# A change to a kernel

A Trainium2 kernel in raw Bass. Each change is traced through the code before it is run; then its result is given, and at the end why.

## The inputs

From the reference program:

~~~python
D_MODEL = 1024
BATCH = 1
SEQ = 512
DEPTH = 1
N_META = 16
D_CONV_GRP = D_MODEL
CONV_WIDTH = 3
CONV_HEADS = 8
SSD_HEADS = 16
SSD_HEAD_DIM = 64
D_SSD = SSD_HEADS * SSD_HEAD_DIM
SSD_GROUPS = 4
D_STATE = 128
SSD_CONV = 4
CHUNK = 128
D_MIX = D_CONV_GRP + D_SSD
SSD_XBC = D_SSD + 2 * SSD_GROUPS * D_STATE
D_IN_PROJ = 3 * D_CONV_GRP + D_SSD + SSD_XBC + SSD_HEADS
N_EXPERTS = 32
TOP_K = 4
D_FF = D_MODEL
SWIGLU_ALPHA = 1.702
SWIGLU_LIMIT = 7.0
MOE_BLOCK = 128
EPS = 1e-5
kernel_name = "hymba_conv_ssd_moe_layer"
_drawn_inputs = setup_inputs
def setup_inputs(seed: int = 0) -> dict:
    key = jax.random.key(seed)
    ks = jax.random.split(key, 24)
    f32 = jnp.float32
    nrm = lambda k, shp, s: jax.random.normal(k, shp, f32) * s
    dt = jnp.exp(jax.random.uniform(ks[9], (DEPTH, SSD_HEADS), f32)
                 * (jnp.log(0.1) - jnp.log(0.001)) + jnp.log(0.001))
    return {
        "x": nrm(ks[0], (BATCH, SEQ, D_MODEL), 1.0),
        "meta_tokens": nrm(ks[1], (N_META, D_MODEL), 1.0),
        "norm_mix_w": 1.0 + nrm(ks[2], (DEPTH, D_MODEL), 0.02),
        "w_in": nrm(ks[3], (DEPTH, D_MODEL, D_IN_PROJ), D_MODEL ** -0.5),
        "conv_short_w": nrm(ks[4], (DEPTH, CONV_WIDTH, D_CONV_GRP), CONV_WIDTH ** -0.5),
        "conv_norm_w": 1.0 + nrm(ks[5], (DEPTH, D_CONV_GRP), 0.02),
        "ssd_conv_w": nrm(ks[6], (DEPTH, SSD_CONV, SSD_XBC), SSD_CONV ** -0.5),
        "ssd_conv_b": nrm(ks[7], (DEPTH, SSD_XBC), 0.01),
        "ssd_dt_bias": dt + jnp.log(-jnp.expm1(-dt)),
        "ssd_a_log": jnp.log(jax.random.uniform(ks[8], (DEPTH, SSD_HEADS), f32, 1.0, 16.0)),
        "ssd_d": 1.0 + nrm(ks[10], (DEPTH, SSD_HEADS), 0.1),
        "ssd_norm_w": 1.0 + nrm(ks[11], (DEPTH, D_SSD), 0.02),
        "w_out": nrm(ks[12], (DEPTH, D_MIX, D_MODEL), D_MIX ** -0.5),
        "norm_ffn_w": 1.0 + nrm(ks[13], (DEPTH, D_MODEL), 0.02),
        "router_w": nrm(ks[14], (DEPTH, D_MODEL, N_EXPERTS), D_MODEL ** -0.5),
        "router_b": nrm(ks[15], (DEPTH, N_EXPERTS), 0.01),
        "w_gate_up": nrm(ks[16], (DEPTH, N_EXPERTS, D_MODEL, 2 * D_FF), D_MODEL ** -0.5),
        "b_gate_up": nrm(ks[17], (DEPTH, N_EXPERTS, 2 * D_FF), 0.01),
        "w_down": nrm(ks[18], (DEPTH, N_EXPERTS, D_FF, D_MODEL), D_FF ** -0.5),
        "b_down": nrm(ks[19], (DEPTH, N_EXPERTS, D_MODEL), 0.01),
        "norm_final_w": 1.0 + nrm(ks[20], (D_MODEL,), 0.02),
    }
def setup_inputs(seed=0):
    import zlib
    import numpy as np
    out = dict(_drawn_inputs(seed))
    spreads = {}
    factors = {'b_gate_up': 8.0, 'b_down': 8.0, 'norm_final_w': 2.946}
    for name, (base, spread) in spreads.items():
        noise = np.random.default_rng([zlib.crc32(name.encode()), seed]).standard_normal(out[name].shape)
        drawn = base * np.exp(spread * noise) if base else spread * noise
        out[name] = __import__('jax').numpy.asarray(drawn.astype(out[name].dtype))
    for name, factor in factors.items():
        out[name] = (out[name] * factor).astype(out[name].dtype)
    return out
~~~

## The kernel

This version passes the check below. Parts that the changes do not touch are left out, as marked.

~~~python
from contextlib import ExitStack
import numpy as np
import concourse.bass as bass
from concourse import mybir
F32 = mybir.dt.float32
F32R = mybir.dt.float32r
BF16 = mybir.dt.bfloat16
I32 = mybir.dt.int32
U32 = mybir.dt.uint32
ALU = mybir.AluOpType
ACT = mybir.ActivationFunctionType
AX_X = mybir.AxisListType.X
ds = bass.ds
P = 128
D = 1024
KC = D // P
META = 16
SEQ = 512
LEN = META + SEQ
TT = SEQ // P
# ... lines 21 to 23 left out
XBC_TILES = 16
EXPERTS, TOPK = 32, 4
EPS = 1e-5
ALPHA, LIMIT = 1.702, 7.0
BLOCK = 96
# ... lines 29 to 35 left out
LANES, LANE = 4, 32
GRANULES = BLOCK // LANE
QUARTER = D // LANES
FF_LANE = D // LANES
FF_BLOCKS = FF_LANE // LANE
SLOTS = 6
HALF = LEN // 2
CHALF = (SEQ + 4) // 2
# ... lines 44 to 51 stand in the diff
class Steps:
    def __init__(self, eng, sem):
        self.eng, self.sem, self.before, self.n = eng, sem, 0, 0
    def done(self, ins):
        ins.then_inc(self.sem, 1)
        self.n += 1
    def settled(self):
        self.eng.wait_ge(self.sem, self.before + self.n)
    def enter(self, i, per):
        self.start, self.per = self.before + self.n, per
        self.before, self.n = i * per + self.start, 0
    def leave(self, times):
        assert self.n == self.per, (self.n, self.per)
        self.before, self.n = self.start + self.per * times, 0
def build(nc, xT_d, xrow_d, par_d, wdt_d, win_d, wout_d, rows_d, rw_d, rb_d, moe_d, bgu_d, bd_d, out_d):
    ctx = ExitStack()
    with ctx:
        def sem(name):
            return ctx.enter_context(nc.semaphore(name))
# ... lines 71 to 76 left out
        yk_d = nc.dram_tensor("expert_rows", [TOPK * SEQ, D], F32).ap()
# ... lines 78 to 83 left out
        late_a = sb("reg_a", [P, XBC_TILES * LEN])
# ... lines 85 to 107 left out
        def view(region, at, *shape):
            n = int(np.prod(shape))
            v = region[:, at:at + n]
            if len(shape) == 2:
                v = v.rearrange("p (a b) -> p a b", a=shape[0])
            if len(shape) == 3:
                v = v.rearrange("p (a b c) -> p a b c", a=shape[0], b=shape[1])
            return v
# ... lines 116 to 142 left out
        h2 = view(late_a, 0, TT, D)
        w_ffn, w_fin = view(reg_k, 0, D), view(reg_k, D, D)
        x_res = view(reg_x, 0, 2, D)
        n2b = view(reg_b, 0, 2, D)
        n2T = view(reg_v, 0, KC, P)
# ... lines 148 to 160 stand in the diff
            return view(ring_r, WOUT_SLOT[r] * PIECE, PIECE)
        def y_hi(t):
# ... lines 163 to 165 left out
        def y_lo(t):
            return view(vcs_r, (2 + t) * SEQ, SEQ)
# ... lines 168 to 175 stand in the diff
        flag = view(late_a, 4928, EXPERTS, BLOCKS_MAX - 1)
        cum = view(late_a, 5120, EXPERTS * (BLOCKS_MAX - 1))
        hit = view(late_a, 5312, EXPERTS * (BLOCKS_MAX - 1))
        hit2 = view(late_a, 5504, EXPERTS * (BLOCKS_MAX - 1))
        gm = view(late_a, 5696, TT, EXPERTS)
        xg = view(moe_f, 5120, GRANULES, QUARTER)
        y_sb = view(moe_f, 1024, GRANULES, QUARTER)
        xT = view(moe_f, 1792, KC, BLOCK)
        glu, up, sig = (view(moe_f, 2560 + n * FF_BLOCKS * BLOCK, FF_BLOCKS, BLOCK) for n in range(3))
# ... lines 185 to 190 stand in the diff
        def yk(m, hf):
            return slot(GU - DN + 2 * m + hf).rearrange("p (k d) -> p k d", k=2)
        y_last = view(moe_f, 6656, D)
        last_gate = view(late_a, 6336, TT, P)
# ... lines 195 to 197 left out
        o_sb = [view(r, n * D, D) for r in (reg_b, reg_x) for n in range(2)]
        par = sb("par", [P, PAR_W])
        wdt = view(reg_x, 0, KC * LANE)
# ... lines 201 to 203 left out
        ident = sb("ident", [P, P])
# ... lines 205 to 220 left out
        gates = sb("gates", [P, TT * TOPK])
        small = sb("small", [P, 8])
        cnt = sb("cnt", [P, EXPERTS])
# ... lines 224 to 230 left out
        idx_next = sb("idx_next", [P, GRANULES * 2], I32)
        idx_kept = [sb(f"idx_kept{n}", [P, GRANULES * 2], I32) for n in range(2)]
# ... lines 233 to 238 stand in the diff
        extra_in = [sem("extra_in0"), sem("extra_in1"), sem("extra_in2")]
# ... lines 240 to 261 left out
        x_res_in, out_done, h2_ready, h2_ss, n2_ready, n2_out = (
            [sem("x_res_in0"), sem("x_res_in1")], sem("out_done"), sem("h2_ready"), sem("h2_ss"), sem("n2_ready"),
# ... lines 264 to 266 left out
            sem("out_hi_ready"), sem("out_lo_ready"), sem("y_hi_ready"), sem("y_lo_ready"))
# ... lines 268 to 274 stand in the diff
            sem("rank_done"), sem("pos_ready"), sem("table_out"), sem("list_ready"), sem("list_out"), sem("list_in"))
# ... lines 276 to 284 left out
        yk_in, o_sum, o_ms, o_ready, out_out = (
            [[sem(f"yk_in{n}_{hf}") for n in range(TT)] for hf in range(2)], sem("o_sum"), sem("o_ms"), sem("o_ready"), sem("out_out"))
# ... lines 287 to 306 left out
        def col(name, at, n=1):
            return par[:, ds(PAR[name] + at, n)]
# ... lines 309 to 312 left out
        def _(sp):
            for n in range(4):
                sp.dma_start(nT[:, 2 * n:2 * n + 2, :], xT_d[:, 2 * n:2 * n + 2, :]).then_inc(xT_in[n], 16)
                if n == 0:
                    sp.dma_start(par[:, :], par_d).then_inc(par_in, 16)
            sp.dma_start(slot(0)[:, 0:KC * 256], win_d[0]).then_inc(w_in[0], 16)
            sp.dma_start(slot(1)[:, 0:KC * 256], win_d[1]).then_inc(w_in[1], 16)
            sp.dma_start(wdt, wdt_d).then_inc(par_in, 16)
# ... lines 321 to 325 left out
            with sp.Fori(1, A_ITER) as i:
                for s in range(2):
                    hold(wl_ready, i * A_TILES - 1 + s)
                    sp.dma_start(slot(s)[:, 0:KC * 256], win_d[ds(2 * i + s, 1)]).then_inc(w_in[s], 16)
            def second(i, waits):
                for s in range(3):
# ... lines 332 to 335 left out
                    sp.dma_start(slot(s)[:, 0:KC * 256], win_d[ds(8 + 3 * i + s, 1)]).then_inc(w_in[s], 16)
# ... lines 337 to 348 left out
            for s in range(4):
                if s < 3:
                    sp.wait_ge(wl_ready, WT_B + B_TILES * (TT - 1) + 4 + s)
                sp.dma_start(slot(s)[:, 0:KC * 256], win_d[8 + 3 * TT + s]).then_inc(w_in[s], 16)
            sp.wait_ge(y_done, TT)
            def wout(r, s):
                sp.dma_start(slot(s)[:, 0:2 * D], wout_d[r]).then_inc(w_in[s], 16)
# ... lines 356 to 370 left out
            for q in range(2):
                sp.dma_start(slot(q), moe_d[0, q]).then_inc(w_in[q], 16)
            for m in range(TT):
                if m == TT - 1:
                    for n in range(4):
                        sp.wait_ge(wout_used, 5 + n)
                        for q in (2 + n, SLOTS + n):
                            sp.dma_start(slot(q), moe_d[0, q]).then_inc(w_in[q], 16)
                    for q in range(SLOTS + 4, PIECES):
                        sp.dma_start(slot(q), moe_d[0, q]).then_inc(w_in[q], 16)
                    sp.dma_start(bias, bgu_d).then_inc(bias_in, 16)
                    sp.dma_start(y_last[BLOCK:P, :], bd_d).then_inc(bd_in, 16)
# ... lines 383 to 385 left out
                sp.wait_ge(n2_ready, m + 1)
                sp.dma_start(n2_d[m * P:(m + 1) * P, :], n2b[:, m % 2, :]).then_inc(n2_out[m % 2], 16)
# ... lines 388 to 399 left out
            def gate_up(j, e, first=0):
                for q in range(first, GU):
                    hold(gu_used, j * GU + (q + 1 - GU))
                    sp.dma_start(slot(q), piece_of(e, q)).then_inc(w_in[q], 16)
# ... lines 404 to 430 left out
            for m in range(TT):
                rows = yk_d.rearrange("(t k) d -> t k d", k=TOPK)[m * P:(m + 1) * P]
                for hf in range(2):
                    sp.dma_start(yk(m, hf), rows[:, 2 * hf:2 * hf + 2, :]).then_inc(yk_in[hf][m], 16)
            for m in range(TT - 1):
                sp.wait_ge(o_ready, m + 1)
                sp.dma_start(out_d[m * P:(m + 1) * P, :], o_sb[m]).then_inc(out_out, 16)
            for hf in range(2):
                c = slice(hf * 512, (hf + 1) * 512)
                sp.wait_ge(o_ready, TT + hf)
                sp.dma_start(out_d[(TT - 1) * P:, c], o_sb[TT - 1][:, c]).then_inc(out_out, 16)
            sp.wait_ge(out_out, 16 * (TT + 1))
        @block.gpsimd
        def _(pool):
# ... lines 445 to 468 left out
            g.iota(v3[:, :, :, 0], pattern=[[P * LANES, TT], [0, TOPK]], base=0, channel_multiplier=LANES).then_inc(consts, 1)
            g.iota(v3[:, :, :, 1], pattern=[[P * TOPK * LANES, TT], [LANES, TOPK]], base=0, channel_multiplier=TOPK * LANES).then_inc(consts, 1)
# ... lines 471 to 505 left out
            pool.wait_ge(table_out, 16 * TT * TOPK)
# ... lines 507 to 510 left out
            def list_rows(base):
                for l in range(LANES):
                    pool.dma_start(idx_raw[l * LANE:(l + 1) * LANE, :],
                                   table_d[ds(base, BLOCK), :].rearrange("(r g) t -> r (g t)", g=GRANULES)).then_inc(idx_in, 16)
            def lane_rows():
                return g.tensor_tensor(idx_next[:, :], idx_raw[:, :], lane_off[:, :], ALU.add)
            def gather():
                for n in range(GRANULES):
                    g.indirect_dma_start(out=xg[:, n, :], out_offset=None, in_=n2_parts,
                                         in_offset=bass.IndirectOffsetOnAxis(
                                             ap=idx_next[:, 2 * n:2 * n + 1].bitcast(U32), axis=0),
                                         bounds_check=SEQ * LANES - 1, oob_is_err=False).then_inc(x_in, 16)
            def scatter():
                for n in range(GRANULES):
                    g.indirect_dma_start(out=yk_parts, in_=y_sb[:, n, :], in_offset=None,
                                         out_offset=bass.IndirectOffsetOnAxis(
                                             ap=idx_now[:, 2 * n + 1:2 * n + 2].bitcast(U32), axis=0),
                                         bounds_check=TOPK * SEQ * LANES - 1, oob_is_err=False).then_inc(y_out, 16)
            def move_rows(to, of):
                g.tensor_copy(to[:, :], of[:, :]).then_inc(idx_moved, 1)
            mid1, mid2 = idx_kept
            list_rows(2 * CAPACITY)
            pool.wait_ge(lane_ready, LANES)
            pool.wait_ge(idx_in, 16 * LANES)
# ... lines 535 to 539 left out
            pool.wait_ge(idx_in, 2 * 16 * LANES)
            g.tensor_tensor(idx_now[:, :], idx_raw[:, :], lane_off[:, :], ALU.add).then_inc(idx_moved, 1)
            pool.wait_ge(idx_moved, 3)
            list_rows(CAPACITY)
            pool.wait_ge(idx_in, 3 * 16 * LANES)
            g.tensor_tensor(mid1[:, :], idx_raw[:, :], lane_off[:, :], ALU.add).then_inc(idx_moved, 1)
# ... lines 546 to 549 left out
            pool.wait_ge(x_in, 16 * GRANULES)
            pool.wait_ge(idx_in, 4 * 16 * LANES)
# ... lines 552 to 558 stand in the diff
            pool.wait_ge(slot_iota_ready, 2 + GRANULES)
# ... lines 560 to 578 left out
        def _(act):
# ... lines 580 to 591 left out
            def split(n, done, s, t, here=None):
                if here is not None:
                    act.wait_ge(w_in[s], here)
                if done is not None:
                    act.wait_ge(tile_done, done)
                a.copy(w_hi[:, n % 2, :], slot(s)[:, t * KC * P:(t + 1) * KC * P]).then_inc(wh_ready, 1)
            split(0, None, 0, 0, 16)
            split(1, None, 1, 0, 16)
            for c in range(KC):
                act.wait_ge(norm_ready, c + 1)
                a.copy(n_hi[:, c, :], nT[:, c, :]).then_inc(nh_ready, 1)
# ... lines 603 to 638 left out
            a.copy(b_tok[0:META, :, :].rearrange("p g n -> p (g n)"), bank[0:META, 6, :]).then_inc(meta_b, 1)
            with act.Fori(0, TT) as i:
# ... lines 641 to 656 left out
                a.copy(b_tok.rearrange("p g n -> p (g n)"), bank[:, 6, :]).then_inc(b_ready, 1)
# ... lines 658 to 677 left out
            def out_high(r):
                act.wait_ge(w_in[WOUT_SLOT[r]], 16 * WOUT_USE[r])
# ... lines 680 to 682 left out
                a.copy(out_hi(r), slot(WOUT_SLOT[r])).then_inc(out_hi_ready, 1)
            def y_high(t):
# ... lines 685 to 691 left out
                a.copy(y_hi(t), y_tile(t)).then_inc(y_hi_ready, 1)
# ... lines 693 to 732 left out
            def root(m, between=None):
                act.wait_ge(h2_ready, m + 1)
                a.activation(junk, h2[:, m, :], ACT.Square, accum_out=small[:, m:m + 1]).then_inc(h2_ss, 1)
# ... lines 736 to 738 left out
                a.activation(small[:, m:m + 1], small[:, m:m + 1], ACT.Sqrt).then_inc(rs_root, 1)
# ... lines 740 to 745 left out
            def route(m, turned=False):
# ... lines 747 to 750 left out
                a.copy(lane_sums, bank[:, 2 * m, 0:P]).then_inc(part_ready, 1)
                act.wait_ge(top_ready, m + 1)
                a.activation(gates[:, m * TOPK:(m + 1) * TOPK], top[:, 0:TOPK], ACT.Exp, bias=small[:, 4:5],
                             accum_out=small[:, 5:6]).then_inc(gate_e, 1)
            for m in range(TT - 1):
                root(m)
                route(m)
# ... lines 758 to 769 stand in the diff
            def sigmoid(j):
                act.wait_ge(glu_ready, j + 1)
                a.activation(sig, glu, ACT.Sigmoid, scale=ALPHA).then_inc(sig_ready, 1)
            def evict(j):
# ... lines 774 to 776 left out
                a.copy(y_sb.rearrange("p g x -> p (g x)"), y[:, 0:GRANULES * QUARTER]).then_inc(y_ready, 1)
# ... lines 778 to 788 left out
            a.activation(small[:, 7:8], ones[:, 0:1], ACT.Sqrt).then_inc(rs_root, 1)
            for m in range(TT):
                act.wait_ge(o_sum, m + 1)
                a.activation(junk, o_sb[m], ACT.Square, accum_out=small[:, m:m + 1]).then_inc(h2_ss, 1)
                act.wait_ge(o_ms, m + 1)
                a.activation(small[:, m:m + 1], small[:, m:m + 1], ACT.Sqrt).then_inc(rs_root, 1)
        @block.vector
        def _(dve):
# ... lines 797 to 799 left out
            def rooted(base=None):
                roots[0] += 1
                dve.wait_ge(rs_root, roots[0] if base is None else base)
# ... lines 803 to 841 left out
            steps.done(v.tensor_scalar(dt_raw_t, bank[:, 4, 0:P + META], col("dt_bias", 0), None, ALU.add))
# ... lines 843 to 852 left out
            for lo, hi in ((0, P), (P, P + META)):
                v.tensor_tensor_scan(acs_t[:, lo:hi], ones[:, 0:hi - lo], da_t[:, lo:hi], 0.0,
                                     ALU.mult, ALU.add).then_inc(acs_ready, 1)
# ... lines 856 to 866 left out
            v.tensor_copy(dtk[0:META, 3 * P:], bank[0:META, 7, 3 * P:3 * (P + LANE)]).then_inc(dtk_ready, 1)
# ... lines 868 to 870 left out
            v.tensor_tensor(xw[0:META, :, :], bank[0:META, 4:6, :].rearrange("p a (h d) -> p (a h) d", d=HD),
                            dtk[0:META, 3 * P + LANE:3 * P + LANE + HEADS].unsqueeze(2).to_broadcast([META, HEADS, HD]), ALU.mult).then_inc(meta_x, 1)
# ... lines 873 to 904 left out
            def chunk_step(i, third=True):
# ... lines 906 to 965 left out
                    ins = v.scalar_tensor_tensor(y_ssd[:, t, ds(i * P, P)], chunk[:, t, :], col("ssd_d", t),
                                                 bank[:, 4 + t // 4, (t % 4) * P:(t % 4 + 1) * P], ALU.mult, ALU.add)
# ... lines 968 to 971 left out
                v.tensor_tensor(state.rearrange("p h d -> p (h d)"), state.rearrange("p h d -> p (h d)"),
                                bank[:, 6:8, :].rearrange("p a b -> p (a b)"), ALU.add).then_inc(state_ready, 1)
# ... lines 974 to 1002 left out
                    v.scalar_tensor_tensor(y_ssd[:, 2 * g + t, :], y_ssd[:, 2 * g + t, :], col("ssd_norm", 2 * g + t),
                                           sq[:, 0, 0:SEQ], ALU.mult, ALU.mult).then_inc(ys_ready, 1)
# ... lines 1005 to 1038 left out
            v.tensor_tensor(r3, r3, col("norm_ffn", 0, KC).unsqueeze(2).to_broadcast([P, KC, EXPERTS]), ALU.mult
                            ).then_inc(rw_ready, 1)
# ... lines 1041 to 1047 left out
            ins.then_inc(stack_ready, 1)
# ... lines 1049 to 1052 left out
            def residual(m):
# ... lines 1054 to 1058 left out
                v.tensor_tensor(h2[:, m, :], x_res[:, m % 2, :], bank[:, 2 * m:2 * m + 2, :].rearrange("p a b -> p (a b)"),
                                ALU.add).then_inc(h2_ready, 1)
            def root_mean(m):
                dve.wait_ge(h2_ss, m + 1)
                v.tensor_scalar(small[:, m:m + 1], small[:, m:m + 1], 1.0 / D, EPS, ALU.mult, ALU.add).then_inc(rs_raw, 1)
                rooted()
                steps.done(v.reciprocal(small[:, m:m + 1], small[:, m:m + 1]))
                steps.settled()
            def scaled(m):
# ... lines 1068 to 1075 stand in the diff
                steps.done(v.scalar_tensor_tensor(logit, bank[:, 2 * m + 1, 0:EXPERTS], small[:, m:m + 1], rb[:, :],
                                                  ALU.mult, ALU.add))
# ... lines 1078 to 1087 left out
                v.tensor_scalar(small[:, 4:5], top[:, 0:1], -1.0, None, ALU.mult).then_inc(top_ready, 1)
                dve.wait_ge(hot_ready, (m + 1) * TOPK)
# ... lines 1090 to 1096 left out
            def gated(m):
# ... lines 1098 to 1100 left out
                gm = gates[:, m * TOPK:(m + 1) * TOPK]
                steps.done(v.tensor_scalar(gm, gm, small[:, 6:7], None, ALU.mult))
            def place(m):
# ... lines 1104 to 1112 stand in the diff
                steps.settled()
                pm = pos_f[:, m * TOPK:(m + 1) * TOPK]
                steps.done(v.tensor_reduce(pm, picked, AX_X, ALU.add))
                steps.settled()
                v.tensor_copy(pos_i[:, m * TOPK:(m + 1) * TOPK], pm).then_inc(pos_ready, 1)
# ... lines 1118 to 1127 left out
                    v.tensor_copy(n2T.rearrange("p c t -> p (c t)")[:, 512:], bank[:, 2 * TT - 1, :]).then_inc(h2_in_rest, 1)
                place(m)
# ... lines 1130 to 1154 stand in the diff
            steps.done(ins)
            steps.settled()
# ... lines 1157 to 1186 left out
            dve.sem_inc(gm_ready, 1)
            def x_transposed(n):
# ... lines 1189 to 1195 stand in the diff
            v.tensor_scalar(up_bias, up_bias, 1.0, None, ALU.add).then_inc(bias_ready, 1)
            dve.wait_ge(bias_ready, 1)
            def activations(j, e, follows=True, at=0, last=False):
                def bias_col(k, b):
                    return bias[:, ds(e * (2 * FF_BLOCKS) + (k * FF_BLOCKS + b), 1)]
                gate, lin = (bank[:, at:at + GRANULES, k * FF_LANE:(k + 1) * FF_LANE].rearrange("p g (b r) -> p g b r", r=LANE)
                             for k in range(2))
                dve.wait_ge(gu_used, j * GU + GU)
                dve.wait_ge(act_ready, j + 1)
                v.transpose(glu.rearrange("p b (g r) -> p g b r", g=GRANULES), gate).then_inc(gate_raw, 1)
                v.transpose(up.rearrange("p b (g r) -> p g b r", g=GRANULES), lin).then_inc(gu_free, 1)
                dve.wait_ge(gate_raw, j + 1)
                for b in range(FF_BLOCKS):
                    ins = v.tensor_scalar(glu[:, b, :], glu[:, b, :], bias_col(0, b), LIMIT, ALU.add, ALU.min)
                ins.then_inc(glu_ready, 1)
                if follows:
                    x_transposed(j + 2)
                dve.wait_ge(gu_free, j + 2)
                for b in range(FF_BLOCKS):
                    ins = v.tensor_scalar(up[:, b, :], up[:, b, :], bias_col(1, b), 1.0 - LIMIT, ALU.add, ALU.max)
                ins.then_inc(up_ready, 1)
                dve.wait_ge(up_ready, j + 1)
                dve.wait_ge(glu_ready, j + 1)
                v.scalar_tensor_tensor(up, up, 1.0 + LIMIT, glu, ALU.min, ALU.mult).then_inc(lin_ready, 1)
                dve.wait_ge(lin_ready, j + 1)
                dve.wait_ge(sig_ready, j + 1)
# ... lines 1222 to 1228 stand in the diff
            steps.settled()
            for m in range(TT):
# ... lines 1231 to 1237 stand in the diff
            activations(ahead, last, last=True)
            roots[0] += 1
# ... lines 1240 to 1251 left out
            v.scalar_tensor_tensor(last_of[0:BLOCK, :], tok_iota[0:BLOCK, :], pos_f[0:BLOCK, 0:1], bank[0:BLOCK, 7, :],
                                   ALU.is_equal, ALU.mult).then_inc(diag_ready, 1)
            dve.wait_ge(dn_used, n_blocks * DN + 2 * DN)
            for l in range(2, LANES):
                for n in range(GRANULES):
                    ins = v.tensor_copy(y_last[n * LANE:(n + 1) * LANE, l * QUARTER:(l + 1) * QUARTER], y_of(l, n))
# ... lines 1258 to 1269 stand in the diff
                v.tensor_tensor(o_sb[m], o_sb[m], bank[:, b:b + 2, :].rearrange("p a b -> p (a b)"), ALU.add
                                ).then_inc(o_sum, 1)
# ... lines 1272 to 1280 left out
            for m in range(TT):
                if m + 1 < TT:
                    rows(m + 1)
                dve.wait_ge(h2_ss, TT + m + 1)
                v.tensor_scalar(small[:, m:m + 1], small[:, m:m + 1], 1.0 / D, EPS, ALU.mult, ALU.add).then_inc(o_ms, 1)
# ... lines 1286 to 1289 left out
        def _(pe):
            mm = nc.tensor.matmul
# ... lines 1292 to 1414 left out
            def head_squares(i, t):
                pe.wait_ge(sq_ready, i * 2 + (1 + t))
                pe.wait_ge(free[t], i * 4 + FREE0 + 3)
                mm(pair(t, 0, SEQ), ones[:, :], sqb[:, t, 0:SEQ], start=True, stop=True).then_inc(tile_done, 1)
# ... lines 1419 to 1492 left out
            def logits(m):
                pe.wait_ge(part_ready, m + 1)
                pe.wait_ge(stack_ready, 1)
                mm(bank[:, 2 * m + 1, 0:EXPERTS], lane_sums, stack, start=True, stop=True).then_inc(logit_done, 1)
            def rank(m):
                pe.wait_ge(hot_ready, (m + 1) * TOPK)
                for n in range(m):
                    pe.wait_ge(mb_ready, n + 1)
                    mm(bank[:, 2 * m + 1, EXPERTS:2 * EXPERTS], ones_bf[:, :], m_bf[:, n * EXPERTS:(n + 1) * EXPERTS],
                       start=n == 0, stop=False)
                for k in range(TOPK):
                    ins = mm(bank[:, 2 * m + 1, EXPERTS:2 * EXPERTS], lt_bf[:, :], onehot[:, m * TOPK + k, :],
# ... lines 1505 to 1530 stand in the diff
            ins.then_inc(out_done, 1)
            for m in range(1, TT):
                if m > 1:
                    rank(m - 2)
                for r in range(4, 8):
# ... lines 1536 to 1539 left out
                        ins.then_inc(out_done, 1)
                    if r == 4:
# ... lines 1542 to 1571 stand in the diff
                    opens = first and g * width % 512 == 0
                    for l in range(LANES):
                        ins = mm(out[l * LANE:(l + 1) * LANE, g * width:(g + 1) * width],
                                 x[:, at, g * LANE:(g + 1) * LANE], w[:, l * width:(l + 1) * width],
                                 start=opens, stop=last, skip_group_check=True)
                return ins
            def piece_here(j, q, skipped=0):
                pe.wait_ge(w_in[q], j * 16 + 16 * (HELD[q] + 1 - skipped))
            def gate_up(j, apart=False, skipped=1, x=xT, between=None, at=0):
                pe.wait_ge(xT_ready, j + 1)
                if at == 0:
                    pe.wait_ge(gu_free, j + 1)
                for q in range(GU):
                    if apart and q < 3:
                        pe.wait_ge(extra_in[q], 16)
# ... lines 1587 to 1593 stand in the diff
                pe.wait_ge(y_ready, j + 1)
                for q in range(GU, PIECES):
# ... lines 1596 to 1599 left out
                        piece_here(j, s)
                    for u in range(2):
# ... lines 1602 to 1618 stand in the diff
            n_blocks = pe.value_load(blocks[0:1, 2 * LIST + 4:2 * LIST + 5], min_val=EXPERTS, max_val=LIST - 1)
            pe.wait_ge(diag_ready, TT)
            pe.wait_ge(gu_free, 3)
            for m in range(TT):
                ins = mm(bank[0:BLOCK, 7, m * P:(m + 1) * P], ones[:, 0:BLOCK], last_gate[:, m, :], start=m == 0, stop=m == TT - 1,
                         skip_group_check=True)
# ... lines 1625 to 1646 left out
def kernel(**inputs):
    import concourse.bacc as bacc
    from concourse.bass_utils import run_bass_kernel_spmd
    a = {k: np.asarray(x) for k, x in inputs.items()}
    def chunks(w):
        return w.reshape(-1, P, w.shape[-1]).transpose(1, 0, 2)
    def tiled(w):
# ... lines 1654 to 1659 stand in the diff
    par[:, PAR["norm_mix"]:][:, :8] = columns(a["norm_mix_w"][0])
    par[:, PAR["conv_short"]:][:, :24] = a["conv_short_w"][0].reshape(3, KC, P).transpose(2, 1, 0).reshape(P, 24)
    par[:, PAR["conv_norm"]:][:, :8] = columns(a["conv_norm_w"][0])
    par[:, PAR["ssd_conv"]:][:, :64] = a["ssd_conv_w"][0].reshape(4, XBC_TILES, P).transpose(2, 1, 0).reshape(P, 64)
# ... lines 1664 to 1671 stand in the diff
    w_in = a["w_in"][0]
    c_b, c_c, c_x, z, xbc = 0, D, 2 * D, 3 * D, 4 * D
# ... lines 1674 to 1676 left out
    pairs += [(z + P * m, z + P * n) for m, n in ((0, 2), (1, 3), (4, 5), (6, 7))]
    win = np.stack([tiled(np.concatenate([w_in[:, m:m + P], w_in[:, n:n + P]], axis=1)) for m, n in pairs])
# ... lines 1679 to 1685 stand in the diff
    moe[:, :GU].reshape(EXPERTS, KC, LANES, LANE, LANES, 2, FF_LANE)[...] = wgu.transpose(0, 2, 1, 3, 5, 4, 6)
    wdn = a["w_down"][0].reshape(EXPERTS, LANES, FF_BLOCKS // 2, 2, LANE, D)
# ... lines 1688 to 1695 stand in the diff
    arrays = {f"in_{k}": np.ascontiguousarray(x) for k, x in arrays.items()}
    nc = bacc.Bacc("TRN2", target_bir_lowering=False, num_devices=1)
    args = [nc.dram_tensor(k, x.shape, mybir.dt.from_np(x.dtype), kind="ExternalInput").ap() for k, x in arrays.items()]
    out = nc.dram_tensor("out_0", (SEQ, D), F32, kind="ExternalOutput").ap()
# ... lines 1700 to 1702 left out
~~~

## The check

Each version is built for the chip and then run in the instruction-level simulator with its race detector on. The run must end, and the outputs must be finite and agree with the reference within bounds. A version can fail by a data race, a semaphore race, a deadlock, NaN or inf, wrong values, a read of memory that it has not written, or a refusal by the build. The simulator fills memory that was never written with NaN and refuses most reads of bytes that still belong to an earlier tile.

## Change 1, to the kernel above

~~~diff
--- before.py
+++ after.py
@@ -44,8 +44,7 @@
 PAR = {}
 _n = 0
 for _name, _w in (("norm_mix", 8), ("conv_short", 24), ("conv_norm", 8), ("ssd_conv", 64), ("ssd_bias", 16),
-                  ("ssd_d", 8), ("ssd_norm", 8), ("dt_bias", 1), ("a_log", 1), ("norm_ffn", 8),
-                  ("norm_lanes", 8)):
+                  ("ssd_d", 8), ("ssd_norm", 8), ("dt_bias", 1), ("a_log", 1), ("norm_ffn", 8)):
     PAR[_name] = _n
     _n += _w
 PAR_W = _n
@@ -148,13 +147,11 @@
         junk = view(late_a, 5824, D)
         onehot = view(late_a, 4096, TT * TOPK * EXPERTS // 2).bitcast(BF16).rearrange("p (a b) -> p a b", a=TT * TOPK)
         slot_iota = view(late_a, 8192, BLOCK)
-        chosen = view(late_a, 7456, TT, BLOCK)
+        chosen = view(late_a, 6848, TT, 2, BLOCK)
         lane_sums = view(late_a, 7840, P)
         stack = view(late_a, 8288, EXPERTS)
         slot_iota1 = view(late_a, 8320, BLOCK)
         own = view(late_a, 8416, TT, 2)
-        chosen1 = view(late_a, 6848, TT, BLOCK)
-        x_first = view(late_a, 5824, D)
         def out_hi(r):
             return view(late_r, r * PIECE, PIECE) if r < 4 else view(ring2_r, (r - 4) * PIECE, PIECE)
         def out_lo(r):
@@ -168,8 +165,6 @@
         def y_tile(t):
             return y_conv[:, t, :] if t < KC else y_ssd[:, t - KC, :]
         x0T = view(moe_f, 8448, KC, BLOCK)
-        def turned_out(hf):
-            return x_first[0:BLOCK, :].rearrange("p (b l r) -> p l b r", b=KC, l=LANES)[:, 2 * hf:2 * hf + 2]
         posb = view(late_a, 4608, TT, EXPERTS)
         picked = view(late_a, 4736, TOPK, EXPERTS)
         logit = view(late_a, 4864, EXPERTS)
@@ -185,6 +180,12 @@
         bias = view(moe_f, 6144, EXPERTS * 2 * FF_BLOCKS)
         act_t = view(moe_f, 7680, FF_BLOCKS, BLOCK)
         act_last = view(moe_f, 8448, FF_BLOCKS, BLOCK)
+        def h2_lane(m, l):
+            return h2[:, m, :].rearrange("p (b l r) -> p l b r", b=KC, l=LANES)[:, l]
+        def lane_of(row, l):
+            return row[:, l * QUARTER:(l + 1) * QUARTER].rearrange("p (b r) -> p b r", b=KC)
+        def token_columns(m, b):
+            return h2[:, m, b * P:(b + 1) * P]
         def y_of(l, n):
             at = n * QUARTER
             return bank[l * LANE:(l + 1) * LANE, 3 + at // 512, at % 512:at % 512 + QUARTER]
@@ -233,6 +234,7 @@
         idx_now = sb("idx_now", [P, GRANULES * 2], I32)
         lane_off = sb("lane_off", [P, GRANULES * 2], I32)
         bank = ctx.enter_context(nc.psum_tensor("bank", [P, 8, 512], F32))
+        turned = bank[:, 0:4, :].rearrange("p k (h s) -> p (k h) s", h=2)
         xT_in = [sem(f"xT_in{n}") for n in range(4)]
         par_in, rows_in, router_in = sem("par_in"), sem("rows_in"), sem("router_in")
         w_in = [sem(f"w_in{s}") for s in range(PIECES)]
@@ -268,7 +270,7 @@
         counted, rw_ready, lanes_done, part_ready, h2_in_rest, hot_ready, mb_ready, chosen_ready, first_done, slot_iota_ready = (
             sem("counted"), sem("rw_ready"), sem("lanes_done"), sem("part_ready"), sem("h2_in_rest"), sem("hot_ready"), sem("mb_ready"),
             sem("chosen_ready"), sem("first_done"), sem("slot_iota_ready"))
-        first_kept, first_turned, stack_ready, xT_half = [sem("first_kept0"), sem("first_kept1")], sem("first_turned"), sem("stack_ready"), sem("xT_half")
+        stack_ready, xT_half = sem("stack_ready"), sem("xT_half")
         n2T_done, n2T_ready, logit_done, top_ready, gate_e = (
             sem("n2T_done"), sem("n2T_ready"), sem("logit_done"), sem("top_ready"), sem("gate_e"))
         rank_done, pos_ready, table_out, list_ready, list_out, list_in = (
@@ -552,7 +554,7 @@
             lane_rows().then_inc(idx_moved, 1)
             pool.wait_ge(idx_moved, 5)
             pool.sem_inc(y_room, 1)
-            pool.wait_ge(first_done, 2)
+            pool.wait_ge(first_done, 4)
             for q in range(GRANULES):
                 g.iota(tok_iota[q * LANE:(q + 1) * LANE, :], pattern=[[LANES, SEQ]], base=q, channel_multiplier=0,
                        allow_small_or_imprecise_dtypes=True).then_inc(slot_iota_ready, 1)
@@ -758,12 +760,6 @@
             steps.done(a.activation(small[:, 7:8], eps_col[:, :], ACT.Sqrt))
             root(3, lambda: turned_rows(3))
             route(3, True)
-            act.wait_ge(first_done, 1)
-            act.wait_ge(h2_ss, TT)
-            a.copy(turned_out(0), bank[0:BLOCK, 0, :].rearrange("p (l b r) -> p l b r", l=2, b=KC)).then_inc(first_kept[0], 1)
-            act.wait_ge(first_done, 2)
-            act.wait_ge(first_turned, 2)
-            a.copy(turned_out(0), bank[0:BLOCK, 3, :].rearrange("p (l b r) -> p l b r", l=2, b=KC)).then_inc(first_kept[0], 1)
             act.wait_ge(gmT_done, 1)
             a.copy(last_of[BLOCK:P, :], bank[0:EXPERTS, 4, :]).then_inc(gmT_ready, 1)
             act.sem_inc(y_ready, 1)
@@ -1068,8 +1064,10 @@
                 dve.wait_ge(rows_in, 16)
                 if m >= 2:
                     dve.wait_ge(n2_out[m % 2], 16)
-                v.scalar_tensor_tensor(n2b[:, m % 2, :], h2[:, m, :], small[:, m:m + 1], w_ffn, ALU.mult, ALU.mult
-                                       ).then_inc(n2_ready, 1)
+                for l in range(LANES):
+                    ins = v.scalar_tensor_tensor(lane_of(n2b[:, m % 2, :], l), h2_lane(m, l), small[:, m:m + 1], lane_of(w_ffn, l),
+                                                 ALU.mult, ALU.mult)
+                ins.then_inc(n2_ready, 1)
             def choose(m):
                 dve.wait_ge(logit_done, m + 1)
                 dve.wait_ge(router_in, 32)
@@ -1104,9 +1102,9 @@
                 dve.wait_ge(rank_done, m + 1)
                 steps.done(v.tensor_tensor(posb[:, m, :], bank[:, 2 * m + 1, EXPERTS:2 * EXPERTS], iota_cap[:, :], ALU.add))
                 steps.settled()
-                v.tensor_scalar(chosen[:, m, :], slot_iota, posb[:, m, 0:1], own[:, m, 0:1], ALU.is_equal, ALU.mult
+                v.tensor_scalar(chosen[:, m, 0, :], slot_iota, posb[:, m, 0:1], own[:, m, 0:1], ALU.is_equal, ALU.mult
                                 ).then_inc(chosen_ready, 1)
-                v.tensor_scalar(chosen1[:, m, :], slot_iota1, posb[:, m, 1:2], own[:, m, 1:2], ALU.is_equal, ALU.mult
+                v.tensor_scalar(chosen[:, m, 1, :], slot_iota1, posb[:, m, 1:2], own[:, m, 1:2], ALU.is_equal, ALU.mult
                                 ).then_inc(chosen_ready, 1)
                 steps.done(v.tensor_tensor(picked, onehot[:, m * TOPK:(m + 1) * TOPK, :],
                                            posb[:, m, :].unsqueeze(1).to_broadcast([P, TOPK, EXPERTS]), ALU.mult))
@@ -1130,25 +1128,21 @@
             root_mean(3)
             choose(3)
             place(3)
-            scaled(3)
-            dve.wait_ge(first_done, 1)
-            v.tensor_copy(turned_out(1), bank[0:BLOCK, 1, :].rearrange("p (l b r) -> p l b r", l=2, b=KC)).then_inc(first_kept[1], 1)
-            def turned_in(to, before):
+            def turned_in(to, e):
                 for n in range(2):
-                    dve.wait_ge(first_turned, before + n + 1)
-                    v.tensor_tensor(to[:, 4 * n:4 * n + 4, :], bank[:, 5 + n, 0:4 * BLOCK].rearrange("p (b s) -> p b s", b=4),
-                                    col("norm_lanes", 4 * n, 4).unsqueeze(2).to_broadcast([P, 4, BLOCK]), ALU.mult
+                    dve.wait_ge(first_done, 2 * e + n + 1)
+                    v.tensor_tensor(to[:, 4 * n:4 * n + 4, :], turned[:, 4 * n:4 * n + 4, e * BLOCK:(e + 1) * BLOCK],
+                                    col("norm_ffn", 4 * n, 4).unsqueeze(2).to_broadcast([P, 4, BLOCK]), ALU.mult
                                     ).then_inc(xT_half, 1)
             turned_in(x0T, 0)
             dve.sem_inc(xT_ready, 1)
             dve.sem_inc(gu_free, 1)
             dve.sem_inc(act_ready, 1)
-            dve.wait_ge(first_done, 2)
-            v.tensor_copy(turned_out(1), bank[0:BLOCK, 4, :].rearrange("p (l b r) -> p l b r", l=2, b=KC)).then_inc(first_kept[1], 1)
+            scaled(3)
             gated(3)
             steps.settled()
             dve.wait_ge(counted, 1)
-            steps.done(v.tensor_copy(cnt[:, :], bank[:, 7, 2 * EXPERTS:3 * EXPERTS]))
+            steps.done(v.tensor_copy(cnt[:, :], bank[:, 4, 0:EXPERTS]))
             steps.settled()
             for b in range(1, BLOCKS_MAX):
                 ins = v.tensor_scalar(flag[:, :, b - 1], cnt[:, :], float(b * BLOCK), None, ALU.is_gt)
@@ -1189,7 +1183,7 @@
                 dve.wait_ge(x_in, n * (16 * GRANULES) - 32 * GRANULES)
                 v.transpose(xT.rearrange("p b (g r) -> p g b r", g=GRANULES),
                             xg.rearrange("p g (b r) -> p g b r", r=LANE)).then_inc(xT_ready, 1)
-            turned_in(xT, 2)
+            turned_in(xT, 1)
             dve.sem_inc(xT_ready, 1)
             dve.wait_ge(bias_in, 16)
             up_bias = bias.rearrange("p (n k b) -> p n k b", k=2, b=FF_BLOCKS)[:, :, 1, :]
@@ -1222,7 +1216,7 @@
                 if not last:
                     dve.wait_ge(dn_used, j * DN + 2 * DN)
                 v.tensor_tensor(act_last if last else act_t, up, sig, ALU.mult).then_inc(act_ready, 1)
-            activations(0, 0, False)
+            activations(0, 0, False, at=5)
             dve.wait_ge(list_in, 16)
             n_blocks = dve.value_load(blocks[0:1, 2 * LIST + 4:2 * LIST + 5], min_val=EXPERTS, max_val=LIST - 1)
             last = dve.value_load(blocks[0:1, ds((n_blocks - 1) * 2 + 1, 1)], min_val=0, max_val=EXPERTS - 1)
@@ -1231,7 +1225,7 @@
                 v.tensor_scalar(last_gate[:, m, :], ident[:, :], gm[:, m, ds(last, 1)], None, ALU.mult).then_inc(diag_ready, 1)
             def expert_of(j):
                 return dve.value_load(blocks[0:1, ds(2 * j + 1, 1)], min_val=0, max_val=EXPERTS - 1)
-            activations(1, 1, at=5)
+            activations(1, 1)
             ahead = dve.value_load(blocks[0:1, 2 * LIST + 5:2 * LIST + 6], min_val=EXPERTS - 1, max_val=LIST - 2)
             with dve.Fori(2, ahead) as j:
                 activations(j, expert_of(j))
@@ -1258,12 +1252,13 @@
             ins.then_inc(diag_ready, 1)
             def rows(m):
                 dve.wait_ge(yk_in[1][m], 16)
-                acc = h2[:, m, :]
-                for k in range(2, TOPK):
-                    steps.done(v.scalar_tensor_tensor(o_sb[m], yk(m, 1)[:, k - 2, :], gates[:, m * TOPK + k:m * TOPK + k + 1], acc,
+                gate = [gates[:, m * TOPK + k:m * TOPK + k + 1] for k in range(TOPK)]
+                for l in range(LANES):
+                    steps.done(v.scalar_tensor_tensor(lane_of(o_sb[m], l), lane_of(yk(m, 1)[:, 0, :], l), gate[2], h2_lane(m, l),
                                                       ALU.mult, ALU.add))
-                    steps.settled()
-                    acc = o_sb[m]
+                steps.settled()
+                steps.done(v.scalar_tensor_tensor(o_sb[m], yk(m, 1)[:, 1, :], gate[3], o_sb[m], ALU.mult, ALU.add))
+                steps.settled()
             def total(m):
                 dve.wait_ge(part_done, m + 1)
                 b = PART_BANK[m]
@@ -1505,26 +1500,20 @@
                              start=m == 0 and k == 0, stop=k == TOPK - 1)
                 ins.then_inc(rank_done, 1)
             def counts():
-                out = bank[:, 2 * TT - 1, 2 * EXPERTS:3 * EXPERTS]
+                out = bank[:, 4, 0:EXPERTS]
                 for n in range(TT - 1):
                     mm(out, ones_bf[:, :], m_bf[:, n * EXPERTS:(n + 1) * EXPERTS], start=n == 0, stop=False)
                 for k in range(TOPK):
                     ins = mm(out, ones_bf[:, :], onehot[:, (TT - 1) * TOPK + k, :], start=False, stop=k == TOPK - 1)
                 ins.then_inc(counted, 1)
-            def pick_first(m, hf):
-                pe.wait_ge(chosen_ready, 2 * m + 1)
-                return mm(bank[0:BLOCK, hf, :], chosen[:, m, :], h2[:, m, hf * 512:(hf + 1) * 512], start=m == 0, stop=m == TT - 1)
-            def pick_second(m, hf):
-                pe.wait_ge(chosen_ready, 2 * m + 2)
-                return mm(bank[0:BLOCK, 3 + hf, :], chosen1[:, m, :], h2[:, m, hf * 512:(hf + 1) * 512], start=m == 0, stop=m == TT - 1)
-            def turn_picked(nth):
-                for n in range(2):
-                    pe.wait_ge(first_kept[n], nth)
+            def pick(m, e0=0, e1=2):
+                pe.wait_ge(chosen_ready, max(4, 2 * m + e1))
                 for b in range(KC):
-                    ins = nc.tensor.transpose(bank[:, 5 + b // 4, (b % 4) * BLOCK:(b % 4 + 1) * BLOCK],
-                                              x_first[0:BLOCK, b * P:(b + 1) * P], ident[0:BLOCK, 0:BLOCK])
-                    if b % 4 == 3:
-                        ins.then_inc(first_turned, 1)
+                    ins = mm(turned[:, b, e0 * BLOCK:e1 * BLOCK], token_columns(m, b),
+                             chosen[:, m, e0:e1, :].rearrange("p e s -> p (e s)"),
+                             start=m == 0 and b % 2 == 0, stop=m == TT - 1, skip_group_check=True)
+                    if m == TT - 1 and b % 4 == 3:
+                        ins.then_inc(first_done, 1)
             pe.wait_ge(consts, 12)
             for r in range(4, 8):
                 ins = out_proj(r, 0)
@@ -1542,30 +1531,19 @@
                         n2_transposes(m - 1)
                     if r == 5:
                         logit_parts(m - 1)
-                        if m > 1:
-                            pick_first(m - 2, 0)
                     if r == 6:
                         logits(m - 1)
-                        if m > 1:
-                            pick_first(m - 2, 1)
-            pe.wait_ge(part_ready, TT - 1)
-            pick_second(0, 0)
-            pick_second(0, 1)
+            pick(0)
             n2_transposes(3)
             rank(2)
-            pick_second(1, 0)
+            pick(1)
             logit_parts(3)
-            pick_second(1, 1)
             logits(3)
-            pick_first(2, 0)
-            pick_first(2, 1)
+            pick(2)
             rank(3)
-            pick_second(2, 0)
-            pick_first(3, 0)
-            pick_first(3, 1).then_inc(first_done, 1)
             counts()
-            pick_second(2, 1)
-            turn_picked(1)
+            pick(3, 0, 1)
+            pick(3, 1, 2)
             def lanes(first_bank, width, x, at, w, first, last):
                 out = bank[:, first_bank:first_bank - (-GRANULES * width // 512), :].rearrange("p a b -> p (a b)")
                 for g in range(GRANULES):
@@ -1587,7 +1565,7 @@
                     else:
                         piece_here(j, q, skipped if q < 3 else 0)
                     lanes(at, 2 * FF_LANE, x, q, extra[q] if apart and q < 3 else slot(q), q == 0, q == GU - 1).then_inc(gu_used, 1)
-                    if between is not None and q == 4:
+                    if between is not None and q == 3:
                         between()
             def down(j, moved=0, x=act_t):
                 pe.wait_ge(act_ready, j + 2)
@@ -1602,17 +1580,15 @@
                         b = 2 * (q - GU) + u
                         ins = lanes(3, QUARTER, x, b, slot(s)[:, u * D:(u + 1) * D], b == 0, b == FF_BLOCKS - 1)
                     ins.then_inc(dn_used, 1)
-            pick_second(3, 0)
-            pick_second(3, 1).then_inc(first_done, 1)
-            pe.wait_ge(xT_half, 2)
-            gate_up(0, skipped=0, x=x0T, between=lambda: turn_picked(2))
+            pe.wait_ge(xT_half, 1)
+            gate_up(0, skipped=0, x=x0T, at=5, between=lambda: pe.wait_ge(xT_half, 2))
             pe.sem_inc(dn_used, 2 * DN)
             pe.wait_ge(gm_ready, 1)
             for m in range(TT):
                 ins = nc.tensor.transpose(bank[0:EXPERTS, 4, m * P:(m + 1) * P], gm[:, m, :], ident[:, :])
             ins.then_inc(gmT_done, 1)
             pe.wait_ge(xT_half, 4)
-            gate_up(1, apart=True, at=5)
+            gate_up(1, apart=True)
             pe.wait_ge(gmT_ready, 1)
             down(0)
             pe.wait_ge(list_in, 16)
@@ -1654,6 +1630,7 @@
         return w.reshape(KC, P, 2, P).transpose(1, 2, 0, 3).reshape(P, -1)
     def columns(x):
         return x.reshape(-1, P).T
+    by_block = np.arange(D).reshape(LANES, KC, LANE).transpose(1, 0, 2).reshape(-1)
     x = a["x"].reshape(SEQ, D)
     tokens = np.concatenate([a["meta_tokens"], x], axis=0)
     par = np.zeros((P, PAR_W), np.float32)
@@ -1664,8 +1641,7 @@
     par[:, PAR["ssd_bias"]:][:, :16] = columns(a["ssd_conv_b"][0])
     par[:, PAR["ssd_d"]:][:, :8] = columns(np.repeat(a["ssd_d"][0], HD))
     par[:, PAR["ssd_norm"]:][:, :8] = columns(a["ssd_norm_w"][0])
-    par[:, PAR["norm_ffn"]:][:, :8] = columns(a["norm_ffn_w"][0])
-    par[:, PAR["norm_lanes"]:][:, :8] = a["norm_ffn_w"][0].reshape(LANES, KC, LANE).transpose(0, 2, 1).reshape(P, KC)
+    par[:, PAR["norm_ffn"]:][:, :8] = columns(a["norm_ffn_w"][0][by_block])
     for l in range(LANES):
         par[l * LANE:l * LANE + HEADS, PAR["dt_bias"]] = a["ssd_dt_bias"][0]
         par[l * LANE:l * LANE + HEADS, PAR["a_log"]] = a["ssd_a_log"][0]
@@ -1679,7 +1655,7 @@
     wdt = np.zeros((P, KC, LANE), np.float32)
     wdt[:, :, :HEADS] = chunks(w_in[:, 6 * D:6 * D + HEADS])
     wdt = wdt.reshape(P, -1)
-    wout = a["w_out"][0].reshape(8, 2, P, D).transpose(0, 2, 1, 3).reshape(8, P, 2 * D)
+    wout = a["w_out"][0][:, by_block].reshape(8, 2, P, D).transpose(0, 2, 1, 3).reshape(8, P, 2 * D)
     rows = np.broadcast_to(np.concatenate([a["norm_ffn_w"][0], a["norm_final_w"]]), (P, 2 * D))
     moe = np.zeros((EXPERTS, PIECES, P, PIECE), np.float32)
     wgu = a["w_gate_up"][0].reshape(EXPERTS, LANES, KC, LANE, 2, LANES, FF_LANE)
@@ -1688,8 +1664,8 @@
     moe[:, GU:].reshape(EXPERTS, FF_BLOCKS // 2, LANES, LANE, 2, D)[...] = wdn.transpose(0, 2, 1, 4, 3, 5)
     bgu = a["b_gate_up"][0].reshape(EXPERTS, 2, LANES, FF_BLOCKS, LANE).transpose(2, 4, 0, 1, 3).reshape(P, -1)
     arrays = {
-        "xT": chunks(tokens.T), "xrow": x, "par": par, "wdt": wdt, "w_in": win, "w_out": wout, "rows": rows,
-        "router_w": chunks(a["router_w"][0]).reshape(P, -1),
+        "xT": chunks(tokens.T), "xrow": x[:, by_block], "par": par, "wdt": wdt, "w_in": win, "w_out": wout, "rows": rows,
+        "router_w": chunks(a["router_w"][0][by_block]).reshape(P, -1),
         "router_b": np.broadcast_to(a["router_b"][0], (P, EXPERTS)), "moe": moe,
         "b_gate_up": bgu, "b_down": a["b_down"][0],
     }
~~~

### Trace

1. The hunks in order.
- `PAR` loses `norm_lanes` (8 columns).
- `chosen` becomes `[TT, 2, 96]` at 6848. `chosen1`, `x_first` and `turned_out` go. `h2_lane`, `lane_of`, `token_columns` and `turned` (banks 0-3, eight 256-column halves) come in.
- `first_kept` and `first_turned` go. The pool waits for `first_done` 4 instead of 2. ACT loses two evictions.
- `scaled` writes `n2b` in four lane pieces. `place` writes both halves of `chosen`. `scaled(3)` moves later.
- `turned_in` reads `turned` and waits on `first_done` 1 to 4. The counts move from bank 7 to bank 4.
- `activations(0)` reads banks 5-7 and `activations(1)` banks 0-2. `rows` adds h2 by lanes.
- PE gets `pick` in place of `pick_first`, `pick_second` and `turn_picked`. `gate_up(0)` writes banks 5-7 and `gate_up(1)` banks 0-2.
- The host permutes the norm column, the w_out columns, xrow and the router rows by `by_block`.

2. Is the permutation consistent? `by_block[b*128 + l*32 + r] = l*256 + b*32 + r`. Both h2 addends follow it: `x[:, by_block]` and `w_out[0][:, by_block]`. `h2_lane(m, l)` yields, at (b, r), feature l*256 + b*32 + r, and `lane_of(row, l)` names natural column l*256 + b*32 + r. So `n2b` and `o_sb` stay natural, matching natural `rows`, `yk` and `b_down`. The router contracts permuted h2 against permuted rows, with `norm_ffn` permuted too. The order agrees.

3. Does `pick` give the layout of `xT`? The product of `token_columns(m, b)` (128 tokens by 128 columns) and `chosen` puts feature l*256 + b*32 + r on partition l*32 + r. The old route was a transpose of the `(l b r)` to `(b l r)` copy. Column b of the new `norm_ffn` is `norm[l*256+b*32+r]`, exactly the removed `norm_lanes`. Slot order still comes from `slot_iota`. Values are right.

4. SBUF space for `chosen`: 4*2*96 = 768 words, 6848 to 7616. `junk` ends at 5824+1024 = 6848, `last_gate` at 6336+512 = 6848, and `lane_sums` starts at 7840. `chosen` overlaps none of these printed views.

5. Accumulation bits. For m = 0, b = 0 has `start` true and clears bank 0; b = 1 has `start` false, finds clear bits in columns 256-447 and overwrites. The same holds for b = 2/3, 4/5 and 6/7. The Trainium skill's PSUM page allows this for groups in disjoint columns when only the first matmul in the bank clears. For m = 3 the two expert halves add onto set bits. No partial sum is lost.

6. Are banks 0-3 free at `pick(0)`? It waits for `chosen_ready` 4. That follows the settled `posb` read of bank 3 in `place(1)`, and through `logit_done` and `part_ready` the ACT reads of banks 0 and 2. Can the wait hang? The old loop already reached 3 at m = 3, r = 5 via `pick_first(1, 0)`, and the fourth increment follows on DVE without a PE wait. `pick(1)` needs 4, and `pick(2)` needs 6, from `place(2)` after `rank(2)`, issued earlier. No cycle is visible.

7. `counts()` in bank 4: the last ACT reader was `lane_sums` for m = 2, covered by `part_ready` 3 in `logits(2)`. It now runs right after `rank(3)`, alongside the `posb` read of bank 7, but in a different bank. DVE reads it after `counted`, and the gm transposes to bank 4 wait on `gm_ready`, after the settled copy. Safe.

8. `gate_up(0)` in banks 5-7 waits for `xT_half` 1, later than the settled `posb` reads of banks 5 and 7; the bank 6 reader is covered by `part_ready` 4. Its q = 0..3 use blocks 0..3 of `x0T`; after q = 3 it waits for `xT_half` 2, before q = 4. `gate_up(1)` in 0-2 waits for `xT_half` 4 and `gu_free` 2. `gate_up(2)` waits for `gu_free` 3, after `activations(1)`. `down(0)` in banks 3-4 comes after `gate_up(0)` and `gate_up(1)`. These close.

9. The split last pick. PE issues `pick(3, 0, 1)`, then at once `pick(3, 1, 2)`. The first writes `turned[:, b, 0:96]` and raises `first_done` to 1 at b = 3 and 2 at b = 7. DVE then passes `dve.wait_ge(first_done, 1)` and reads `turned[:, 0:4, 0:96]`, which is banks 0 and 1. After `first_done` 2 it reads banks 2 and 3.

10. What holds PE off those banks meanwhile? `pick(3, 1, 2)` writes `turned[:, 0, 96:192]`, bank 0, all four quadrants. Its only wait is `pe.wait_ge(chosen_ready, max(4, 8))`. The eighth increment comes from `place(3)`, which DVE runs before `turned_in(x0T, 0)`, so it says nothing about that read. `xT_half`, the reader's signal, is waited on only after both picks. Nothing orders the DVE read of bank 0, columns 0-95, against the PE write of bank 0, columns 96-191. Banks 1, 2 and 3 have the same problem.

11. Do disjoint columns excuse it? The PSUM page states that a TensorE write with a VectorE read in one bank × quadrant collides even at disjoint columns, and that guards must be by bank and quadrant. Can timing keep them apart? DVE still has a product, a reduce and a copy to finish after `chosen_ready` 8, while PE goes through eight 96-column fp32 matmuls and starts the second half. The windows lie near each other, with no wait between. The old code kept the second expert in banks 3 and 4, apart from 0 and 1, so this exposure is new.

12. The rest. `turned_in(xT, 1)` waits for 3 and reads banks 0-1 while PE is in 2-3, then waits for 4; that is clean. `scaled(3)` still precedes `gated(3)` and waits for `n2_out[1]`, fed by rows already sent. The pool's `first_done` 4 is reached by the four increments. In `rows`, the four lane pieces are settled before the in-place add.

13. Forecast: layout, bits, buffers and counts hold. The one fault found is the unordered same-bank read and write of step 10, expected to appear as a PSUM bank conflict. The doubt is whether the detector counts disjoint columns of a bank as a conflict on this schedule; if it goes by bytes, the version passes.

Verdict before the run: it fails with a data race (chance of passing: 35 in 100).

### Result

The version failed with a data race.

~~~text
PsumBankConflict: PSUM bank conflict (core 0): DVE READ(bank) and the earlier PE WRITE(bank) both use PSUM bank 0, partitions 0-31, and nothing orders them: the earlier instruction is PE instruction #2769 and engine DVE is only synchronized with PE instructions through #2763.
Prior Instruction I-5284 :  PE Matmult out=[dt.float32@bank_set+352:[[4096, 128], [1, 96]]] in=[dt.float32@reg_a_set+7520:[[8448, 128], [1, 96]], dt.float32@reg_a_set+3200:[[8448, 128], [1, 128]]] start_tensor_calc=False stop_tensor_calc=True tile_size=(128, 128) tile_position=(0, 0) 
Current Instruction I-2581 : DVE TensorTensor wait:S[first_done]>=1 out=[dt.float32@moe_f_set+8448:[[9216, 128], [1, 384]]] in=[dt.float32@bank_set:[[4096, 128], [256, 4], [1, 96]], dt.float32@par_set+138:[[146, 128], [1, 4], [0, 96]]] op=AluOpType.mult  update:S[xT_half]++1
~~~

## Trying a fix

Step 10 found this fault. PE #2769 is the `pick(3, 1, 2)` matmul, whose 96-column output starts at word 352 in bank 0; DVE I-2581 is `turned_in(x0T, 0)`, released by `first_done` 1 and covering PE only through #2763. PE needs `xT_half` 2 before the second half.

~~~diff
--- before.py
+++ after.py
@@ -1544,4 +1544,5 @@
             counts()
             pick(3, 0, 1)
+            pe.wait_ge(xT_half, 2)
             pick(3, 1, 2)
             def lanes(first_bank, width, x, at, w, first, last):
~~~

`xT_half` 2 follows both DVE reads, of banks 0-1 and 2-3, so the second half starts after them. No cycle appears: those reads need `first_done` 1 and 2, which `pick(3, 0, 1)` supplies, and `place(3)` needs only the earlier `rank(3)`. Semaphore totals and space stay unchanged. This added wait can create no new race; the remaining risk is a later fault that the conflict hid, perhaps in the swapped banks or on a left-out line. Chance of passing: 82 in 100.

The patched version passed the check.

The run confirms that one wait closes the reported race and that no second fault showed in the simulator; the patched version was not run on a chip. It cures the fault and keeps both halves of the split pick. It gives up the overlap of `pick(3, 1, 2)` with both reads of `turned_in(x0T, 0)`; `xT_half` 1 before b = 0 and 2 before b = 4 would be a finer guard. No other printed place needs mending.

## Why change 1 failed

The rule is the one on the Trainium skill's PSUM page: a TensorE write and a VectorE read in one bank and quadrant collide even at disjoint columns, giving status 1004 and wrong read data. A chip would be exposed whenever they overlap. Before the change the picks of the second expert wrote banks 3 and 4, apart from banks 0 and 1, from which the first expert's picked rows were copied. The transposes of both experts did share banks 5 and 6, but there PE waited for `xT_half` 2 before `turn_picked(2)`.

The trace in hindsight. Step 10 decided it, with the right cause. The result settles the doubt of step 13: the detector goes by bank and not by bytes, and reports the pair from missing ordering. Steps 5 to 8, on accumulation bits, the freed banks and `xT_half`, are supported by the patched version, which keeps the same flags and banks. That includes step 5's sentence on the two expert halves at m = 3, since the split stays. The waits for `xT_half` 1 and 2 around `gate_up(0)` are now met beforehand, so that run does not test them alone. The message names only bank 0, partitions 0-31; the same pattern in banks 1 to 3 follows from the code and is not run separately.

To carry over. When PE writes a PSUM bank again after it has raised a semaphore that lets another engine read that bank, as in an accumulation split into two passes, check that the later write is ordered after that read. Disjoint columns do not separate two engines within one bank and quadrant.
